# A change to a kernel

A Trainium2 kernel in Tile. Each change is traced through the code before it is run; then its result is given, and at the end why.

## The reference

~~~python
import jax, jax.numpy as jnp
from jax import lax
import numpy as np
D_MODEL = 2048
BATCH = 1
SEQ = 256
DEPTH = 1
N_META = 16
POOL_WIDTH = D_MODEL // 2
POOL_WINDOWS = (2, 4, 8, 16)
N_POOL_GROUPS = len(POOL_WINDOWS)
POOL_GROUP_DIM = POOL_WIDTH // N_POOL_GROUPS
CONV_WIDTH = D_MODEL // 2
CONV_KERNEL = 31
D_FF = 4 * D_MODEL
IN_COLS = POOL_WIDTH + 2 * CONV_WIDTH + 2 * D_MODEL
RMS_EPS = 1e-6
LN_EPS = 1e-5
kernel_name = "hybrid_pool_conformer_gated_block"
def rms_norm(x, g):
    xf = x.astype(jnp.float32)
    y = xf * lax.rsqrt(jnp.mean(xf * xf, axis=-1, keepdims=True) + RMS_EPS)
    return (y * g.astype(jnp.float32)).astype(x.dtype)
def layer_norm(x, g, b):
    xf = x.astype(jnp.float32)
    mu = jnp.mean(xf, axis=-1, keepdims=True)
    var = jnp.mean(jnp.square(xf - mu), axis=-1, keepdims=True)
    y = (xf - mu) * lax.rsqrt(var + LN_EPS)
    return (y * g.astype(jnp.float32) + b.astype(jnp.float32)).astype(x.dtype)
def causal_multiscale_pool(z, w_grp, scale):
    B, L, _ = z.shape
    zf = z.astype(jnp.float32).reshape(B, L, N_POOL_GROUPS, POOL_GROUP_DIM)
    cs = jnp.cumsum(zf, axis=1)
    pos = jnp.arange(L)
    means = []
    for g, w in enumerate(POOL_WINDOWS):
        csg = cs[:, :, g]
        lag = jnp.pad(csg[:, : L - w], ((0, 0), (w, 0), (0, 0)))
        cnt = jnp.minimum(pos + 1, w).astype(jnp.float32)[None, :, None]
        means.append((csg - lag) / cnt)
    pooled = jnp.stack(means, axis=2)
    d = (pooled - zf).astype(z.dtype)
    y = jnp.einsum('blgc,gcd->blgd', d, w_grp).reshape(B, L, POOL_WIDTH)
    return y * scale
def conformer_conv(v, gate, w_dw, b_dw, ln_g, ln_b):
    a = v * jax.nn.sigmoid(gate)
    c = lax.conv_general_dilated(
        a, w_dw[:, None, :], window_strides=(1,),
        padding=[(CONV_KERNEL - 1, 0)],
        dimension_numbers=('NWC', 'WIO', 'NWC'),
        feature_group_count=CONV_WIDTH) + b_dw
    return jax.nn.silu(layer_norm(c, ln_g, ln_b))
def setup_inputs(seed: int = 0) -> dict:
    key = jax.random.key(seed)
    ks = jax.random.split(key, 24)
    f32 = jnp.float32
    n = lambda k, shape, s: jax.random.normal(k, shape, f32) * s
    gain = lambda k, shape: 1.0 + 0.05 * jax.random.normal(k, shape, f32)
    return {
        "x": jax.random.normal(ks[0], (BATCH, SEQ, D_MODEL), f32),
        "meta": n(ks[1], (N_META, D_MODEL), 1.0),
        "g_pre_mix": gain(ks[2], (DEPTH, D_MODEL)),
        "w_in": n(ks[3], (DEPTH, D_MODEL, IN_COLS), D_MODEL ** -0.5),
        "w_pool_grp": n(ks[4], (DEPTH, N_POOL_GROUPS, POOL_GROUP_DIM, POOL_GROUP_DIM), POOL_GROUP_DIM ** -0.5),
        "pool_scale": gain(ks[5], (DEPTH, POOL_WIDTH)),
        "w_pool_out": n(ks[6], (DEPTH, POOL_WIDTH, D_MODEL), POOL_WIDTH ** -0.5),
        "w_dw": n(ks[7], (DEPTH, CONV_KERNEL, CONV_WIDTH), CONV_KERNEL ** -0.5),
        "b_dw": n(ks[8], (DEPTH, CONV_WIDTH), 0.02),
        "conv_ln_g": gain(ks[9], (DEPTH, CONV_WIDTH)),
        "conv_ln_b": n(ks[10], (DEPTH, CONV_WIDTH), 0.02),
        "w_conv_out": n(ks[11], (DEPTH, CONV_WIDTH, D_MODEL), CONV_WIDTH ** -0.5),
        "w_o": n(ks[12], (DEPTH, D_MODEL, D_MODEL), D_MODEL ** -0.5),
        "g_post_mix": gain(ks[13], (DEPTH, D_MODEL)),
        "g_pre_mlp": gain(ks[14], (DEPTH, D_MODEL)),
        "w_up": n(ks[15], (DEPTH, D_MODEL, D_FF), D_MODEL ** -0.5),
        "w_down": n(ks[16], (DEPTH, D_FF, D_MODEL), D_FF ** -0.5),
        "g_post_mlp": gain(ks[17], (DEPTH, D_MODEL)),
    }
def reference(x, meta, g_pre_mix, w_in, w_pool_grp, pool_scale, w_pool_out,
              w_dw, b_dw, conv_ln_g, conv_ln_b, w_conv_out, w_o, g_post_mix,
              g_pre_mlp, w_up, w_down, g_post_mlp):
    B = x.shape[0]
    meta_b = jnp.broadcast_to(meta[None].astype(x.dtype), (B, N_META, D_MODEL))
    h = jnp.concatenate([meta_b, x], axis=1)
    splits = np.cumsum([POOL_WIDTH, CONV_WIDTH, CONV_WIDTH, D_MODEL]).tolist()
    for l in range(DEPTH):
        u = rms_norm(h, g_pre_mix[l])
        proj = u @ w_in[l]
        z_pool, v_conv, g_conv, gate_a, gate_b = jnp.split(proj, splits, axis=-1)
        y_a = causal_multiscale_pool(z_pool, w_pool_grp[l], pool_scale[l]) @ w_pool_out[l]
        y_b = conformer_conv(v_conv, g_conv, w_dw[l], b_dw[l],
                             conv_ln_g[l], conv_ln_b[l]) @ w_conv_out[l]
        m = jax.nn.sigmoid(gate_a) * y_a + jax.nn.sigmoid(gate_b) * y_b
        h = h + rms_norm(m @ w_o[l], g_post_mix[l])
        u = rms_norm(h, g_pre_mlp[l])
        f = jnp.square(jax.nn.relu(u @ w_up[l])) @ w_down[l]
        h = h + rms_norm(f, g_post_mlp[l])
    return h[:, N_META:]
_drawn_inputs = setup_inputs
def setup_inputs(seed=0):
    import zlib
    import numpy as np
    out = dict(_drawn_inputs(seed))
    spreads = {}
    factors = {'b_dw': 3.682, 'conv_ln_b': 6.905}
    for name, (base, spread) in spreads.items():
        noise = np.random.default_rng([zlib.crc32(name.encode()), seed]).standard_normal(out[name].shape)
        drawn = base * np.exp(spread * noise) if base else spread * noise
        out[name] = __import__('jax').numpy.asarray(drawn.astype(out[name].dtype))
    for name, factor in factors.items():
        out[name] = (out[name] * factor).astype(out[name].dtype)
    return out
~~~

## The kernel

This version passes the check below. Parts that the changes do not touch are left out, as marked.

~~~python
from contextlib import ExitStack
import concourse.bass as bass
import concourse.tile as tile
from concourse import mybir
from concourse.masks import make_identity
from concourse._compat import with_exitstack
F32 = mybir.dt.float32
F32R = mybir.dt.float32r
I32 = mybir.dt.int32
AF = mybir.ActivationFunctionType
ALU = mybir.AluOpType
PSUM = bass.MemoryType.PSUM
P = 128
CK = 4
CW = 512
RMS_EPS = 1e-6
LN_EPS = 1e-5
class Plan:
# ... lines 19 to 30 stand in the diff
                before.add(self.writer[b])
        for b in writes:
            before.update(self.readers.get(b, ()))
            if b in self.writer:
                before.add(self.writer[b])
        for b in reads:
            self.readers.setdefault(b, []).append(i)
        for b in writes:
            self.writer[b] = i
            self.readers[b] = []
        before.discard(i)
        self.work.append((engine, cost, f, sorted(before), late))
    def order(self):
        n = len(self.work)
        after = [[] for _ in range(n)]
        for i, (_, _, _, before, _) in enumerate(self.work):
            for b in before:
                after[b].append(i)
        due, t = [float("inf")] * n, 0.0
        for i, (engine, cost, _, _, _) in enumerate(self.work):
            if engine == "PE":
                due[i] = t
                t += cost
        for i in reversed(range(n)):
            _, cost, _, _, late = self.work[i]
            for a in after[i]:
                due[i] = min(due[i], due[a] - cost - late - self.HOP)
# ... lines 58 to 64 stand in the diff
            e = self.work[i][0]
            return max(clock[self.SHARED.get(e, e)], free_at[i])
        for _ in range(n):
            best = None
            for e, q in queue.items():
                can = [i for i in (q[:1] if e in self.FIXED else q) if not missing[i]]
# ... lines 71 to 77 stand in the diff
            start[best] = begin(best)
            done = clock[self.SHARED.get(e, e)] = start[best] + cost
            queue[e].remove(best)
            for a in after[best]:
                hop = self.HOP if self.work[a][0] != e else 0.0
# ... lines 83 to 85 left out
        return sorted(range(n), key=lambda i: (start[i], i))
# ... lines 87 to 89 left out
class Tiles:
    def __init__(self, rooms, n):
        self.rooms, self.n, self.shape = rooms, n, rooms[0].shape
# ... lines 93 to 96 left out
def hybrid_block(ctx: ExitStack, tc: tile.TileContext, ins: dict, out: bass.AP):
# ... lines 98 to 100 left out
    T, D = x.shape
    M = meta.shape[0]
    L = M + T
    NT = T // P
    KD = D // P
# ... lines 106 to 108 left out
    NG, GD, _ = w_grp.shape
# ... lines 110 to 112 left out
    w_up = ins["w_up"][0]
    w_down = ins["w_down"][0]
    w_dw = ins["w_dw"][0]
    TAPS, CC = w_dw.shape
# ... lines 117 to 119 left out
    FF = w_up.shape[1]
    PAD = TAPS - 1 - M
    assert PAD >= 0 and KP == KC == 8
    const = ctx.enter_context(tc.tile_pool(name="const", bufs=1))
    big = ctx.enter_context(tc.tile_pool(name="big", bufs=1))
    raws = ctx.enter_context(tc.tile_pool(name="raws", bufs=3))
    parts = ctx.enter_context(tc.tile_pool(name="parts", bufs=1))
    tmp = ctx.enter_context(tc.tile_pool(name="tmp", bufs=2))
    dram = ctx.enter_context(tc.tile_pool(name="dram", bufs=1, space=bass.MemoryType.DRAM))
# ... lines 129 to 142 left out
    def flush(n=0):
        while len(late) > n:
            late.pop(0)()
    def drain(us=None):
        credit["us"] += us or 0.0
        while pending and (us is None or credit["us"] >= pending[0][0]):
# ... lines 149 to 161 left out
    def columns(w, k0, nk, c0, shape=(CK, CW)):
        ck, cw = shape
        return [(w[(k0 + kc) * P:(k0 + kc + ck) * P, c0:c0 + cw]
                 .rearrange("(k p) c -> p k c", p=P), shape) for kc in range(0, nk, ck)]
    NB = D // CW
# ... lines 167 to 171 left out
    FIRST = len(stream)
    for h in range(1, CC // HALF_CW):
        for c0 in (PW, PW + CC):
            stream += columns(w_in, 0, KD, c0 + h * HALF_CW, HALF)
    for h in range(PW // HALF_CW):
        stream += columns(w_in, 0, KD, h * HALF_CW, HALF)
    standing_chunks = set()
    for n in range(2 * D // CW):
        stream += columns(w_in, 0, KD, G0 + n * CW)
    stream.append((w_grp.rearrange("g (k p) c -> p (g k) c", p=P), (NG * GD // P, GD)))
    for w, nk in ((w_pool_out, KP), (w_conv_out, KC)):
        for n in range(NB):
            stream += columns(w, 0, nk, n * CW)
    stream += columns(w_o, CK, CK, 0) + columns(w_o, 2 * CK, CK, 0)
    UP0 = len(stream)
    PF = 2 * CW
    NP = FF // PF
    standing_chunks.update(range(len(stream), len(stream) + NB + 2))
    stream += columns(w_up, 0, KD, 0)
    stream += columns(w_up, 0, KD, CW, HALF)
    opened = []
    at = {"n": 0, "parts": 0}
    LINE = 16
    KEYS = [f"{tag}{b}" for tag in ("lo", "hi") for b in range(3)]
    ready = {}
    def part_room(key, name):
        return parts.tile([P, CK * CW + 3 * LINE], F32R, tag=key, name=name)
    for key in KEYS:
        ready[key] = part_room(key, f"{key[:2]}_{key[2]}")
    def part_tile(tag, n, standing=False):
        key = f"{tag}{n % 3}"
        room = ready.pop(key) if key in ready else part_room(key, f"{tag}_{n}")
        place = 2 if standing and tag == "hi" else 1
        shift = (place - 1 - 3 * KEYS.index(key)) % 4 * LINE
        return room[:, shift:shift + CK * CW]
    def open_chunk(loads=None):
# ... lines 208 to 214 left out
        if n < FIRST:
# ... lines 216 to 225 left out
        pieces = rows if n < FIRST else 4 if n == FIRST else 1
        k = rows // pieces
        def high(sl, cs):
            nc.scalar.copy(hi[:, sl, cs], raw[:, sl, cs])
# ... lines 230 to 238 left out
        if n == 0:
            todo[:1] = [piece(0, slice(h * HALF_CW, (h + 1) * HALF_CW)) for h in range(2)]
        opened.append((hi, lo, todo, flat))
# ... lines 242 to 248 stand in the diff
            if c < len(opened):
                split_pieces(c)
        flush()
        return opened.pop(0)[:2]
    rb = const.tile([P, L], F32, name="rb")
    nc.vector.memset(rb[:, :P], 1.0)
    ident = const.tile([P, P], F32, name="ident")
    make_identity(nc, ident)
    ones = const.tile([P, P], F32R, name="ones")
    nc.vector.tensor_copy(ones, rb[:, :P])
    warm = const.tile([P, 1], F32, name="warm")
    def warm_up(func):
        nc.scalar.activation(warm, f32(ones)[:, 0:1], func)
    const.tile([P, 8], F32, name="shift")
# ... lines 263 to 266 left out
    for name in ("g_pre_mix", "pool_scale", "b_dw", "conv_ln_g", "conv_ln_b", "g_pre_mlp"):
        cols[name] = n_cols
        n_cols += ins[name].shape[1] // P
    vecs = const.tile([P, n_cols], F32, name="vecs")
    g2 = const.tile([P, 2, L], F32, name="g2")
    def load_rows(queue, room, *names):
        rows = g2[:48, room, :P]
        n = 0
        for name in names:
            v = ins[name][0].rearrange("(k p) -> k p", p=P)
            queue.dma_start(rows[n:n + v.shape[0], :], v)
            n += v.shape[0]
        return rows, n, names[0]
    def rows_to_columns(rows, n, name):
        pv = misc_tile(f"pv_{name}")
        nc.tensor.transpose(pv[:, :n], rows[:n, :], ident[:n, :n])
# ... lines 283 to 288 left out
    RH = M * KD // P
    m_rows = big.tile([P, RH, P], F32, tag="a", name="m_rows")
# ... lines 291 to 308 left out
    ssq = const.tile([P, NT + 1, 2], F32, name="ssq")
    nc.gpsimd.memset(ssq, 1.0)
    nc.gpsimd.memset(ssq[:, NT, 1:], 0.0)
    rows_of = const.tile([P, RH, M], F32, name="rows_of")
    nc.gpsimd.memset(rows_of, 1.0)
    for sign, base in ((1, 0), (-1, KD - 1)):
        nc.gpsimd.affine_select(rows_of, rows_of, pattern=[[sign * P, RH], [-sign * KD, M]],
                                compare_op=ALU.is_ge, fill=0.0, base=base,
                                channel_multiplier=sign)
    row_ssq = const.tile([P, RH], F32, name="row_ssq")
    idle = acc_tile("idle")
    def keep_warm(n):
        for _ in range(n):
# ... lines 322 to 324 left out
        nc.scalar.activation(tmp.tile([P, P], F32, tag="junk", bufs=1, name=f"sqm_{h}"), m_rows[:, h, :], AF.Square,
                             accum_out=row_ssq[:, h:h + 1])
# ... lines 327 to 385 left out
        for n, part in enumerate(parts):
# ... lines 387 to 406 left out
        mm2_high(acc, hi, act, k, cs, first, stop=last)
# ... lines 408 to 438 left out
    def conv_tile(q):
        def first():
# ... lines 441 to 500 left out
    for k in range(KD):
# ... lines 502 to 516 left out
        squares = {6: (0, 0), 8: (1, 0)}
# ... lines 518 to 523 left out
    for _ in range(3):
# ... lines 525 to 575 left out
        def add(q):
            at_ = first_col(g + q // GK) + lo_
            def f():
                nc.vector.tensor_add(dst[:, q:q + GK, at_:], src[:, q:q + GK, at_:],
                                     src[:, q:q + GK, at_ - w:L - w])
            return f
# ... lines 582 to 668 left out
    after = []
# ... lines 670 to 682 left out
    def block(n):
        return slice(n * CW, (n + 1) * CW)
# ... lines 685 to 730 left out
        for e, key in enumerate(keys):
# ... lines 732 to 775 left out
    later = {}
    class Norm:
        def __init__(self, name):
            self.ssq = const.tile([P, NT, NB], F32, name=f"ssq_{name}")
            self.v, self.q, self.r = (const.tile([P, NT, 1], F32, name=f"{n}_{name}")
                                      for n in "vqr")
# ... lines 782 to 803 left out
    def square_of(src, norm, t, n, scale=1.0):
        junk = tmp.tile([P, CW], F32, tag="junk", bufs=1, name=f"sq_{norm}_{n}_{t}")
        nc.scalar.activation(junk, src, AF.Square, scale=scale, accum_out=norm[:, t, n:n + 1])
# ... lines 807 to 814 left out
    plan = Plan()
# ... lines 816 to 821 left out
    COLS_OF = {"P": 0, "R": 2}
    INTO = {"4": (1, 0), "2": (0, 0), "3": (0, 1), "5": (1, 1)}
# ... lines 824 to 851 left out
    for i, s in enumerate(steps):
        key = raw_key(s)
# ... lines 854 to 858 left out
        if s == "P6":
            key = block_key("P", "3")
        if key not in wanted and key not in room_at:
            wanted.append(key)
    wanted += [("U", n) for n in range(3)]
    def loads_o():
        while wanted and free_rooms:
            key = wanted[0]
# ... lines 867 to 903 left out
    def place_h1():
        later["h1"] = big.tile([P, NT, D], F32, tag="k8", bufs=2, name="h1")
# ... lines 906 to 908 left out
        plan.add("DVE", 2.22, lambda: nc.vector.tensor_add(a_, a_, b_),
                 reads=(f"raw{to}", f"raw{room}"), writes=(f"raw{to}",))
# ... lines 911 to 924 left out
        for key, last in last_use.items():
# ... lines 926 to 934 left out
        plan.add("DVE", 0.62, lambda: nc.vector.tensor_sub(dst[:, :, 1, :], src,
                                                           f32(dst[:, :, 0, :])),
                 reads=("A", name), writes=(name,))
# ... lines 938 to 944 left out
    begun = set()
    given = [0]
    gives = []
    def product_o(i):
        s = steps[i]
        q = (first_p + i) % 3
        parts_ = [f"hi{q}", f"lo{q}"]
        def add(bank, form, names, start, stop):
            begun.add(bank)
            plan.add("PE", 2.72, lambda: multiply(banks_o[bank], boxes[i], form, start, stop),
                     reads=parts_ + names, writes=(bank,))
        if s[0] == "X":
            n, kb = int(s[1]), int(s[2])
            for t in range(1 if i >= len(steps) - 2 else NT):
                bank = f"c{t}{n}"
# ... lines 960 to 962 left out
        bank = "ab"["PR".index(g)] if n in "167" else "c%d%d" % (INTO[n][0], COLS_OF[g] + INTO[n][1])
# ... lines 964 to 992 left out
    def load_g_mix():
        later["g_mix"] = g = big.tile([P, D], F32, tag="a", name="g_mix")
# ... lines 995 to 1009 left out
    last_step, made = {}, []
# ... lines 1011 to 1013 left out
    for i, s in enumerate(steps):
# ... lines 1015 to 1036 left out
        if i == max(last_step[n] for n in range(NB - 1)):
            for t in range(NT):
                plan.add("DVE", 0.4, lambda t=t: norm1.start(t), reads=(f"ssq{t}",),
                         writes=(f"v{t}",))
    assert not gives
# ... lines 1042 to 1045 left out
    def split_early(n, tag, gone):
        raw = room_of[room_at["U", n]][:, :CK * CW]
        def high():
            early[n] = both = big.tile([P, 2, CK * CW], F32R, tag=tag, name=f"parts_up{n}")
            nc.scalar.copy(both[:, 0, :], raw)
# ... lines 1051 to 1056 left out
        plan.add("DVE", 2.22, low, reads=(name, f"early{n}"), writes=(f"early{n}",))
# ... lines 1058 to 1060 left out
    h1 = later["h1"]
# ... lines 1062 to 1067 left out
    def u2_tiles(t0, n, k0, nk):
        pt = misc_tile(f"ht_{t0}_{k0}").rearrange("p (k c) -> p k c", k=nk)
        for i in range(nk):
            for t in range(n):
                nc.tensor.transpose(pt[:, i, t * P:(t + 1) * P],
                                    h1[:, t0 + t, (k0 + i) * P:(k0 + i + 1) * P], ident)
# ... lines 1074 to 1083 left out
    assert NT == 2 and NB == 4 and CK == 4
    def last_block(t):
        last_factor(og[:, t, block(NB - 1)], last_o[t], NB - 1)
    square_of(last_o[0], norm1.ssq, 0, NB - 1)
# ... lines 1088 to 1100 left out
    square_of(last_o[1], norm1.ssq, 1, NB - 1)
# ... lines 1102 to 1106 left out
    for i, f in enumerate(chain[1:]):
        f()
        low(i)
    for i in range(len(chain) - 1, CK):
# ... lines 1111 to 1116 stand in the diff
                kk = kc * CK + k
                mm2_high(acc, ups[kc][0], u2, (k, kk), slice(j * P, (j + 1) * P),
                         t == 0 and kk == 0, slice(t * P, (t + 1) * P))
    def up_low(kc):
        for k in range(CK):
            for j, acc in enumerate(accs):
# ... lines 1123 to 1134 stand in the diff
    residual(0, 3)
    late_low()
    up_high(0, 1)
    up_low(0)
# ... lines 1139 to 1144 stand in the diff
        high, low = u2_tiles(0, NT, k0, 2)
        high()
        low(0)
# ... lines 1148 to 1156 left out
    for b in range(2):
        room = big.tile([P, b * LINE + KD * T], F32R, tag=f"s{b}", name=f"forms_{b}")
        forms.append(room[:, b * LINE:].rearrange("p (f k a t) -> p f k a t", f=4, k=KH, a=2))
# ... lines 1160 to 1165 left out
    def q_room(f):
        if f == S4Q and "s4" not in later:
            later["s4"] = tmp.tile([P, CW], F32, tag="junk", bufs=1, name="s4_q")
        return (later["s4"] if f == S4Q else F_raw[:, f, :]).rearrange("p (k t) -> p k t", k=KH)
    room_of = {}
    for b, tag in enumerate("ac"):
# ... lines 1172 to 1174 left out
    banks = {"u0": acc_tile("bank_u0"), "u1": acc_tile("bank_u1")}
    Z = ("zp1", "zp2", "zq1", "zq2")
    for j in range(4):
        banks[Z[j]] = accs[j]
# ... lines 1179 to 1195 stand in the diff
    col_halves = [slice(h * HALF_CW, (h + 1) * HALF_CW) for h in range(2)]
    RAW_OF = {"P1": "B11", "P5": "B11", "P6": "B11", "P4": "B11", "P3": "B22", "P7": "B12",
              "P2": "B21", "Q1": "X1", "Q5": "X1", "Q6": "X1", "Q4": "X1", "Q3": "X4",
              "Q7": "X3", "Q2": "X2"}
    SUM_FOR = {"P6": ("B11", "B22"), "P4": ("B11", "B21"), "Q6": ("X1", "X4"), "Q4": ("X1", "X2")}
    BRINGS = {"P1": ("B11", "B12"), "Q1": ("X1", "X3"), "add:P": ("B12", "B22"),
              "add:Q": ("X3", "X4")}
    AT = {"B11": (0, 0), "B12": (0, 1), "B21": (1, 0), "B22": (1, 1),
          "Y1": (0, 0), "Y2": (1, 0), "Y3": (0, 1), "Y4": (1, 1),
          "X1": (0, 2), "X2": (1, 2), "X3": (0, 3), "X4": (1, 3)}
    def source(what, i):
# ... lines 1207 to 1229 stand in the diff
    for n, (_, _, raws_) in enumerate(uses):
        for r in raws_:
            if r not in last_use:
                to_load.append(r)
# ... lines 1234 to 1236 left out
    def load(r):
        src, (rows, width) = source(*r)
        room = room_at[r] = free_rooms.pop(0)
# ... lines 1240 to 1243 left out
    def loads():
        while to_load and free_rooms:
            load(to_load.pop(0))
# ... lines 1247 to 1249 left out
    for m_, (hi_, lo_, _, _) in enumerate(opened):
        split_at[m_] = {"hi": hi_, "lo": lo_}
    FOURTH = 3
    wide_from = 1 + products.index("P5")
    oldest = [first_n % 3, (first_n + 1) % 3, (first_n + 2) % 3]
    oldest = oldest[len(opened):] + oldest[:len(opened)]
    before = {}
    for m_ in range(len(opened), len(products)):
# ... lines 1258 to 1261 left out
        oldest.append(slot)
        before[m_] = max((e for e, q in enumerate(slots) if q == slot), default=-1)
        slots.append(slot)
    def part_of(tag, m_, standing):
        if slots[m_] != FOURTH:
            return part_tile(tag, slots[m_], standing)
        if "pair" not in later:
            later["pair"] = big.tile([P, 2, CK * CW], F32R, tag="k8", bufs=2, name="fourth_pair")
        return later["pair"][:, HALVES.index(tag), :]
    def split_raw(m_, room, names):
# ... lines 1272 to 1276 left out
        def high():
            box["hi"] = part_of("hi", m_, up).rearrange("p (k c) -> p k c", k=rows)
            nc.scalar.copy(box["hi"], raw)
# ... lines 1280 to 1283 left out
        plan.add("DVE", 2.22, low, reads=names + [f"hi{q}"], writes=(f"lo{q}",))
    def weights(m_):
        while uses and uses[0][0] <= m_:
            done = len(last_use_order) - len(uses)
            at_, what, raws_ = uses.pop(0)
            rooms = [room_at[r] for r in raws_]
            names = [f"raw{r}" for r in rooms]
            if what == "sum":
                plan.add("DVE", 2.22, lambda a_=room_of[rooms[0]][:, :CK * CW],
                         b_=room_of[rooms[1]][:, :CK * CW]: nc.vector.tensor_add(a_, a_, b_),
                         reads=names, writes=names[:1])
            elif what[:5] == "bring":
                src, (rows, _) = source(what[6:], raws_[0][1])
                plan.add("POOL", 5.5, lambda src=src, dst=room_of[rooms[0]][:, :CK * CW].rearrange(
                    "p (k c) -> p k c", k=rows): nc.gpsimd.dma_start(dst, src, accum_op=ALU.add),
                    reads=names, writes=names, late=4.0)
            else:
                split_raw(at_, rooms[0], names)
            for r in raws_:
                if last_use[r] == done:
# ... lines 1304 to 1315 stand in the diff
        nc.vector.tensor_scalar(v, v, 1.0 / D, RMS_EPS, op0=ALU.mult, op1=ALU.add)
    def root2():
        box2["q"] = tmp.tile([P, NT], F32, tag="rs", bufs=1, name="rs_q_2")
        nc.scalar.activation(box2["q"], box2["v"], AF.Sqrt)
    def diag2():
# ... lines 1321 to 1323 left out
        box2["diag"] = tmp.tile([P, T], F32R, tag="junk", bufs=1, name="diag2")
        for t in range(NT):
            nc.vector.tensor_scalar_mul(box2["diag"][:, t * P:(t + 1) * P], ident, p2[:, t:t + 1])
    def eps_of_scaled():
        nc.vector.tensor_scalar(eps2.bitcast(I32), r2.bitcast(I32), MANTISSA, ONE,
                                op0=ALU.bitwise_and, op1=ALU.bitwise_or)
        for _ in range(2):
# ... lines 1331 to 1335 left out
    def scale_u2(g):
        both_ = u2[:, g * CK:(g + 1) * CK].rearrange("p k a t -> p (k a) t")
        plan.add("DVE", 2.22, lambda: nc.vector.tensor_mul(
            both_, f32(both_), rb[:, None, :T].broadcast_to([P, 2 * CK, T])),
# ... lines 1340 to 1345 stand in the diff
                nc.scalar.copy(box[j], accs[j][:, :T])
            return f
        def total(j):
# ... lines 1349 to 1353 left out
        for j in range(2):
            plan.add("ACT", 0.28, half(j), reads=(acc_names[j],), writes=(f"t{j}",))
            plan.add("DVE", 0.35, total(j), reads=(acc_names[j], f"t{j}"), writes=(s_name,))
        rest = (h, pr, i, s_name, box)
        if "rb" in plan.writer:
# ... lines 1359 to 1364 stand in the diff
        def relu_times():
            s = box["s"]
            nc.vector.scalar_tensor_tensor(s, s, 0.0, rb[:, None, :T].broadcast_to([P, 2, T]),
# ... lines 1368 to 1370 left out
        if i == 0:
            plan.add("DVE", 0.62, relu_times, reads=(s_name, "rb"), writes=(s_name,))
# ... lines 1373 to 1381 left out
        if h == 0:
            plan.add("ACT", 0.3, lambda: nc.scalar.copy(q_(S1Q), a_(A2)),
                     reads=(s_name,), writes=(f"q1{pr}",))
            plan.add("DVE", 0.35, lambda: nc.vector.tensor_sub(q_(S3Q), a_(A1), a_(A2)),
                     reads=(s_name,), writes=(f"q3{pr}",))
        else:
            plan.add("DVE", 0.35, lambda: nc.vector.tensor_sub(q_(S1Q), q_(S1Q), a_(A2)),
                     reads=(s_name, f"q1{pr}"), writes=(f"q1{pr}",))
        if at_step[0] >= free_from(h, i - 1):
            into_forms(h, pr, i, s_name, box)
        else:
            deferred.append((h, pr, i, s_name, box))
    deferred = []
    at_step = [0]
    def free_from(h, i):
# ... lines 1397 to 1403 stand in the diff
            return box["s"].rearrange("p j (f t) -> p f j t", f=2)[:, :n]
        if h == 1:
            def a_(f):
                return box["s"][:, :, f * P:(f + 1) * P]
            plan.add("DVE", 0.35, lambda: nc.vector.scalar_tensor_tensor(
                q_room(S2Q)[:, ks], q_room(S3Q)[:, ks], -1.0, a_(A2), op0=ALU.mult,
                op1=ALU.subtract), reads=(s_name, f"q3{pr}"), writes=(f"q3{pr}",))
            plan.add("DVE", 0.35, lambda: nc.vector.tensor_add(
                q_room(S4Q)[:, ks], a_(A1), q_room(S2Q)[:, ks]),
                reads=(s_name, f"q3{pr}", "junk"), writes=(f"q4{pr}",))
        plan.add("ACT", 0.1 + 0.215 * n, lambda: nc.scalar.copy(dst(0), src()), reads=(s_name,),
                 writes=(A,))
        plan.add("DVE", 0.08 + 0.27 * n, lambda: nc.vector.tensor_sub(dst(1), src(), f32(dst(0))),
                 reads=(s_name, A), writes=(A + "l",))
# ... lines 1418 to 1424 stand in the diff
        G = forms[b]
        src = [f"{q_name}{pr}" for pr in range(2)] + ["junk"] * (q == S4Q)
        plan.add("ACT", 0.53, lambda: nc.scalar.copy(G[:, f, :, 0, :], q_room(q)),
                 reads=src, writes=(name,))
        plan.add("DVE", 0.62, lambda: nc.vector.tensor_sub(
            G[:, f, :, 1, :], q_room(q), f32(G[:, f, :, 0, :])),
            reads=src + [name], writes=(name + "l",))
    def up_done(h, pr, i, accs, acc_names):
        if i == 0:
            t, n = ((0, 1), (1, 0), (1, 1), (1, 2))[2 * h + pr]
            up_pair(h, pr, i, accs, acc_names, f"F{t}{n}", lambda: F(t, n))
        else:
            n = 4 * i + 2 * h + pr
            assert all(4 * i_ + 2 * h_ + pr_ > n - 4 for h_, pr_, i_, _, _ in deferred)
            up_pair(h, pr, i, accs, acc_names, f"s{n % 4}",
# ... lines 1440 to 1442 left out
    HALF_OF = {f"{g}{n}": h for g in "PQ" for n, h in enumerate((0, 1, 1, 1, 0, 1, 0), 1)}
    last_reader = {}
    for e, (s, i) in enumerate(steps):
        if s[0] in "PQXY":
            last_reader[HALF_OF[s] if s in HALF_OF else AT[s][0], i] = e
    def act_names(h, f):
        if f in (A1, A2):
            return [f"A{h}{pr}{l}" for pr in range(2) for l in ("", "l")]
        name = {(0, S3): "S3", (0, S1): "S1", (1, S2): "S2", (1, S4): "S4"}[h, f]
        return [name, name + "l"]
    def down(acc, box, h, f, start, stop, cs=slice(0, CW)):
        for k in range(KH):
            for n, (a_, w_) in enumerate(((0, "hi"), (0, "lo"), (1, "hi"))):
# ... lines 1456 to 1458 left out
    FORM = {"P1": (0, A1), "P2": (1, A1), "P3": (1, S4), "P4": (1, A2), "P5": (0, S1),
            "P6": (1, S2), "P7": (0, S3)}
    FORM.update({"Q" + s[1]: f for s, f in FORM.items()})
    BANK_OF = {"6": "a", "7": "a", "4": "a", "5": "b", "3": "b"}
    COL0 = {"P": 0, "Q": 2}
    GIVES = {"6": (0, 1, -1), "7": (1, 1, -1), "4": (1, 0, 1), "5": (1, 1, 1), "3": (0, 1, 1)}
    given = set()
    begun = set()
    def bank_of(s):
        return BANK_OF.get(s[1]) or f"z{s[0].lower()}{s[1]}"
    def give(bank, t, n, sign=1):
        first_ = (t, n) not in given
        given.add((t, n))
        src, dst, name = banks[bank], F(t, n), f"F{t}{n}"
# ... lines 1473 to 1477 left out
        plan.add("DVE", 0.62, f, reads=(bank, name), writes=(name,))
    def merge(dst, src, t, n, add_):
        plan.add("DVE", 0.62, lambda: add_(banks[dst], F(t, n), banks[src]),
                 reads=(src, f"F{t}{n}"), writes=(dst,))
    def half_names(m_):
        return [f"hi{slots[m_]}", f"lo{slots[m_]}"]
    def product_up(m_, s, i):
        h, pr, c = int(s[1]), "ab".index(s[2]), int(s[3])
        pair = [banks["u0"], banks["u1"]]
# ... lines 1487 to 1493 left out
        if c == 1:
            up_done(h, pr, i, pair, ("u0", "u1"))
    FIRST_BANK = {(2, 0): "zq2", (2, 1): "zq1", (3, 0): "a", (3, 1): "b"}
    LAST_BANK = {(0, 0): "zp2", (2, 0): "zq2", (2, 1): "u1", (3, 0): "u0"}
# ... lines 1498 to 1503 left out
                reads=half_names(m_) + act_names(h, f), writes=(name,))
            if h == 1 and (n, t) != (2, 0) and i == 0:
                give(name, t, n)
# ... lines 1507 to 1513 stand in the diff
        if s[1] in GIVES:
            t, n, sign = GIVES[s[1]]
            give(bank, t, n + COL0[s[0]], sign)
    def merge_sums(g):
        dst, src, held = banks[f"z{g}2"], banks[f"z{g}1"], {}
        for e, cs in enumerate(col_halves):
            def hold(e=e, cs=cs):
                held[e] = tmp.tile([P, T], F32, tag="v", bufs=5, name=f"held_{g}{e}")
                nc.scalar.copy(held[e], src[:, cs])
# ... lines 1523 to 1525 left out
            plan.add("DVE", 0.35, total, reads=(f"z{g}2", f"held{g}{e}"), writes=(f"z{g}2",))
# ... lines 1527 to 1540 left out
        return f
    q0 = (first_n - 1) % 3
    for j in range(4):
# ... lines 1544 to 1552 stand in the diff
    plan.add("ACT", 0.3, root2, reads=("v2",), writes=("q2",))
# ... lines 1554 to 1560 stand in the diff
            deferred.remove(rest)
            into_forms(*rest)
        if s == "R":
            plan.add("PE", 0.9, rows2, reads=("diag2",), writes=("b",))
            plan.add("DVE", 0.4, lambda: nc.vector.tensor_copy(rb[:, :T], banks["b"][:, :T]),
# ... lines 1566 to 1571 left out
        for w in range(m_, min(m_ + 4, len(products))):
            if before.get(w, -1) >= m_:
                break
# ... lines 1575 to 1580 stand in the diff
        if i == NP - 1 and s in ("P1", "P2"):
            ends_of["p"] -= 1
            if not ends_of["p"]:
                merge_sums("p")
        if i == NP - 2 and s in ("Q1", "Q2"):
# ... lines 1586 to 1594 stand in the diff
        if (s, i) == ("U1b1", 1):
            plan.add("DVE", 0.9, eps_of_scaled, reads=("diag2",), writes=("eps2",))
    room_g, *rooms_h, room_f = (free_rooms.pop(0) for _ in range(NT + 2))
# ... lines 1598 to 1601 left out
    for t in range(NT):
        plan.add("SP", 3.1, lambda t=t: nc.sync.dma_start(room_of[rooms_h[t]][:, :D], kept[:, t]),
                 reads=("h1",), writes=(f"raw{rooms_h[t]}",), late=2.0)
# ... lines 1605 to 1613 left out
    def sum_of_squares(t, n):
        src, name = tokens_of(t, n)
        plan.add("ACT", 0.65, lambda: square_of(src, norm3.ssq, t, n), reads=(name,),
                 writes=("junk", f"ssq{t}{n}"))
    def times_g(t, n):
        src, name = tokens_of(t, n)
        plan.add("DVE", 0.62, lambda: nc.vector.tensor_mul(
            dst_of(t, n * CW, (n + 1) * CW), src, g_mlp[:, block(n)]),
            reads=(name, f"raw{room_g}"), writes=[f"out{t}{n}"] + (
                ["q30", "q31", "S3"] if (t, n) == (0, 0) else [name] if n < 2 else [f"raw{room_f}"]))
    def before_last(t):
        sum_of_squares(t, NB - 2)
        times_g(t, NB - 2)
        plan.add("DVE", 0.4, lambda: norm3.start(t, eps2[:, t:t + 1]),
                 reads=["eps2"] + [f"ssq{t}{n}" for n in range(NB - 1)], writes=(f"v{t}",))
    for t in range(NT):
        for n in range(NB - 2):
            sum_of_squares(t, n)
            times_g(t, n)
    for e, cs in enumerate(col_halves):
        plan.add("DVE", 0.35, lambda e=e, cs=cs: nc.vector.tensor_sub(
            banks["ab"[e]][:, cs], F(1, 3)[:, cs], banks["zq1"][:, cs]), reads=("zq1", "F13"),
            writes=("ab"[e],))
    def finish_down(t, cuts, aside=None):
# ... lines 1638 to 1648 left out
        for n, (c0, c1) in enumerate(pieces):
            def f(n=n, c0=c0, c1=c1, queue=(nc.sync, nc.scalar)[(n + (aside is not None)) % 2]):
                if aside and n == 0:
                    later["aside"] = scaled_aside()
# ... lines 1653 to 1656 left out
                if aside and n == 1:
                    nc.sync.dma_start(*later["aside"])
            cols = [(c0, c1)] + [aside] * (aside is not None and n == 0)
            plan.add("DVE", 0.7, f, reads=[f"out{t}{b}" for a0, a1 in cols
# ... lines 1661 to 1679 left out
    for e, cs in enumerate(col_halves):
# ... lines 1681 to 1685 left out
        def half_done(e=e, cs=cs):
            s_ = banks["ab"[e]][:, cs]
            junk = tmp.tile([P, CW], F32, tag="junk", bufs=1, name=f"sq_last_{e}")
# ... lines 1689 to 1727 left out
~~~

## The check

Each version is built for the chip and then run in the instruction-level simulator with its race detector on. The run must end, and the outputs must be finite and agree with the reference within bounds. A version can fail by a data race, a semaphore race, a deadlock, NaN or inf, wrong values, a read of memory that it has not written, or a refusal by the build. The simulator fills memory that was never written with NaN and refuses most reads of bytes that still belong to an earlier tile. Tile gives a tile its slot at its first write; tiles of one tag take their slots in the order in which the code first writes them, while other ready work may be reordered; a deadlock over slots is found when the kernel is built.

## Change 1, to the kernel above

~~~diff
--- before.py
+++ after.py
@@ -19,12 +19,15 @@
     HOP = 0.15
     FIXED = ("PE", "SP")
     SHARED = {"POOL": "SP"}
-    def __init__(self):
+    def __init__(self, **taken):
+        self.taken = taken
         self.work = []
+        self.waits_for, self.patience = [], 0.0
         self.writer = {}
         self.readers = {}
     def add(self, engine, cost, f, reads=(), writes=(), late=0.0):
         i = len(self.work)
+        self.waits_for.append(max(self.HOP, self.patience))
         before = set()
         for b in reads:
             if b in self.writer:
@@ -58,7 +61,7 @@
         missing = [len(w[3]) for w in self.work]
         free_at = [0.0] * n
         engines = {w[0] for w in self.work}
-        clock = {self.SHARED.get(e, e): 0.0 for e in engines}
+        clock = {self.SHARED.get(e, e): self.taken.get(e, 0.0) for e in engines}
         queue = {e: [i for i in range(n) if self.work[i][0] == e] for e in sorted(engines)}
         start = [0.0] * n
         def begin(i):
@@ -71,7 +74,7 @@
                 if not can:
                     continue
                 first = min(begin(i) for i in can)
-                i = min((i for i in can if begin(i) <= first + self.HOP), key=lambda i: (due[i], i))
+                i = min((i for i in can if begin(i) <= first + self.waits_for[i]), key=lambda i: (due[i], i))
                 if best is None or begin(i) < begin(best):
                     best = i
             e, cost, _, _, late = self.work[best]
@@ -242,7 +245,40 @@
     def split_pieces(c):
         while opened[c][2]:
             opened[c][2].pop(0)()
+    NP = w_up.shape[1] // (2 * CW)
+    MADE = {i: ("P7",) + ("P6", "Q7", "Q6") * (i == 0) + ("P6",) * (i == NP - 1) for i in range(NP)}
+    PAIR = {"7": ((0, 1), (1, 1)), "6": ((0, 0), (0, 1), (1, 1))}
+    sums_of_down = {}
+    beside = []
+    def sum_of_down(i, s):
+        to = dram.tile([P, CK * CW + 3 * LINE], F32, name=f"sum_{s}_{i}")
+        to = to[:, :CK * CW].rearrange("p (k c) -> p k c", k=CK)
+        sums_of_down[s, i] = to
+        parts_ = [columns(w_down, (2 * i + h) * CK, CK, ((s[0] == "Q") * 2 + n) * CW)[0][0]
+                  for h, n in PAIR[s[1]]]
+        seven = sums_of_down.get((s[0] + "7", i))
+        if s[1] == "6" and seven is not None:
+            parts_[1:] = [seven]
+        for n, part in enumerate(parts_):
+            beside.append((to, part, {"accum_op": ALU.add} if n else {}))
+    for i, names in MADE.items():
+        for s in names:
+            sum_of_down(i, s)
+    fetched = [0, 0]
+    def beside_step():
+        n = fetched[0] - 2
+        fetched[0] += 1
+        if n < 0 or n % 2 or not beside:
+            return
+        to, part, how = beside.pop(0)
+        marks = rows_of.rearrange("p h m -> p (h m)")
+        a = fetched[1] % (RH * M // 2)
+        fetched[1] += 1
+        nc.scalar.copy(marks[:, a:a + 1], ident[:, :1])
+        nc.gpsimd.tensor_copy(marks[:, RH * M // 2 + a:RH * M // 2 + a + 1], marks[:, a:a + 1])
+        nc.gpsimd.dma_start(to, part, **how)
     def fetch(ahead=2):
+        beside_step()
         for c in range(ahead + 1):
             if c == len(opened) and at["n"] < len(stream):
                 open_chunk()
@@ -1111,6 +1147,12 @@
         low(i)
     residual(1, 0)
     accs = acc_tiles("up00")
+    ssq2 = const.tile([P, NT, NB], F32, name="ssq2")
+    squares = [(0, 0), (0, 1), (0, 2), (1, 0), (1, 1), (1, 2), (1, 3), (0, 3)]
+    def squares_h1(count):
+        for _ in range(count):
+            t, n = squares.pop(0)
+            square_of(h1[:, t, block(n)], ssq2, t, n)
     def up_high(kc, t):
         for k in range(CK):
             for j, acc in enumerate(accs):
@@ -1123,12 +1165,14 @@
                 mm2_low(acc, ups[kc][1], u2, (k, kc * CK + k), slice(j * P, (j + 1) * P))
     up_high(0, 0)
     both(u2_tiles(0, 1, 2 * CK, CK))
+    squares_h1(1)
     up_high(1, 0)
     parts_ = u2_tiles(1, 1, 0, CK)
     residual(1, 1)
     both(parts_)
     up_high(2, 0)
     both(u2_tiles(1, 1, CK, CK))
+    squares_h1(3)
     residual(1, 2)
     last_block(1)
     residual(1, 3)
@@ -1139,6 +1183,7 @@
     both(u2_tiles(1, 1, 2 * CK, CK))
     up_high(1, 1)
     up_low(1)
+    squares_h1(1)
     open_chunk()
     split_pieces(0)
     for k0 in (3 * CK, 3 * CK + 2):
@@ -1179,17 +1224,21 @@
     banks["a"] = misc_tile("bank_a")
     banks["b"] = misc_tile("bank_b")
     ov = out[0].rearrange("(t p) d -> p t d", p=P)
-    plan = Plan()
-    FIRST_PIECE = "U1a0 U1a1 U1b0 R U1b1"
-    PIECE = "U1b1"
-    PLAIN = "X3 P1 U0a0+ X1 U0a1+ X4 U0b0+ U0b1+ U1a0+ P5 add:P P6 U1a1+ P3 X2 P7 U1b0+ P4 P2"
-    BLOCKS = "P1 U0a0+ U0a1+ Q1 P5 P6 add:P P3 P7 P2 P4 Q5 U0b0+ U0b1+ Q3 Q6 add:Q U1a0+ U1a1+ Q7 U1b0+ Q2 Q4"
-    MODES = [PLAIN] + [BLOCKS] * (NP - 2)
-    LAST_PIECE = "U1b1 P1 P5 P6 add:P P3 X1 P7 P2 P4 X2 X3 X4"
+    plan = Plan(ACT=2.9, DVE=5.3)
+    FIRST = ("U1a0 U1a1 R U1b0 Q1 U1b1 U0a0+ P1 U0a1+ P2 U0b0+ U0b1+ P5 P6 U1a0+ add:P P3 P7 "
+             "Q5 P4 Q3 Q6 U1a1+ Q7 add:Q U1b0+ Q2 Q4")
+    ODD = ("U1b1 U0a0+ P1 P2 U0a1+ Q1 U0b0+ P5 P6 add:P P3 P7 U0b1+ Q5 add:Q U1a0+ P4 Q3 Q6 "
+           "U1a1+ Q7 Q2 Q4 U1b0+")
+    EVEN = ("U1b1 U0a0+ P1 Q1 U0a1+ P5 P6 P3 P2 add:P P7 U0b0+ P4 Q5 U0b1+ U1a0+ Q6 Q2 add:Q "
+            "Q3 U1a1+ Q7 U1b0+ Q4")
+    NEXT_TO_LAST = ("U1b1 P1 U0a0+ P2 Q1 P5 U0a1+ P6 add:P P3 U0b0+ P7 Q5 P4 Q3 U0b1+ Q6 "
+                    "add:Q U1a0+ Q7 U1a1+ Q2 U1b0+ U1b1+ Q4")
+    LAST = ("P1 X1 P5 P6 add:P P3 P7 P2 P4 X2 X3 X4")
+    assert not beside
     steps = []
     for i in range(NP):
-        text = ((FIRST_PIECE if i == 0 else PIECE) + " " + MODES[i] if i < NP - 1 else
-                LAST_PIECE)
+        text = (FIRST if i == 0 else LAST if i == NP - 1 else
+                NEXT_TO_LAST if i == NP - 2 else (EVEN, ODD)[i % 2])
         steps += [(s[:-1], i + 1) if s[-1] == "+" else (s, i) for s in text.split()]
     told = [s for s in steps if s[0] != "R" and s[0][:3] != "add"]
     products = [s for s, _ in told]
@@ -1207,23 +1256,39 @@
         if what[0] == "U":
             h, pr, c = int(what[1]), "ab".index(what[2]), int(what[3])
             return columns(w_up, c * HALF[0], HALF[0], i * PF + h * CW + pr * HALF_CW, HALF)[0]
+        if what[-1] == "*":
+            return sums_of_down[what[:-1], i], (CK, CW)
         h, n = AT[what]
         return columns(w_down, (i * 2 + h) * KH, KH, n * CW)[0]
+    SECOND = {"P": "B21", "Q": "X2"}
+    def made(s, i):
+        return s in MADE.get(i, ())
     def raw_of(s, i):
-        return (RAW_OF.get(s, s), i)
+        whose = s[0] + {"4": "6"}.get(s[1], s[1])
+        if s[0] in "PQ" and made(whose, i):
+            return whose + "*", i
+        return RAW_OF.get(s, s), i
+    def sum_of(s, i):
+        if s not in SUM_FOR or made(s, i) or s[1] == "4" and made(s[0] + "7", i):
+            return None
+        return [raw_of(s, i), (SUM_FOR[s][1], i)]
+    def brought(s, i):
+        if s[:3] == "add" and made(s[-1] + "7", i):
+            return raw_of(s[-1] + "4", i), SECOND[s[-1]]
+        return s in BRINGS and ((BRINGS[s][0], i), BRINGS[s][1])
     uses = []
     m_ = 0
     for s, i in steps:
         if s == "R":
             continue
         if m_ >= len(opened):
-            if s in SUM_FOR:
-                uses.append((m_, "sum", [(r, i) for r in SUM_FOR[s]]))
-            if s in RAW_OF or s[:3] != "add":
+            if sum_of(s, i):
+                uses.append((m_, "sum", sum_of(s, i)))
+            if s[:3] != "add":
                 uses.append((m_, "split", [raw_of(s, i)]))
-            if s in BRINGS:
-                to, what = BRINGS[s]
-                uses.append((m_, "bring " + what, [(to, i)]))
+            if brought(s, i):
+                to, what = brought(s, i)
+                uses.append((m_, "bring " + what, [to]))
         m_ += s[:3] != "add"
     last_use = {}
     to_load = []
@@ -1304,12 +1369,9 @@
                     free_rooms.append(room_at[r])
             loads()
     last_use_order = list(uses)
-    ssq2 = const.tile([P, NT, NB], F32, name="ssq2")
     r2, p2, eps2 = (const.tile([P, NT], F32, name=n) for n in ("r2", "p2", "eps2"))
     EXPONENT, MANTISSA, ONE = 0x7F800000, 0x007FFFFF, 0x3F800000
     box2 = {}
-    def square_h1(t, n):
-        return lambda: square_of(h1[:, t, block(n)], ssq2, t, n)
     def mean2():
         box2["v"] = v = tmp.tile([P, NT], F32, tag="tot", name="tot2")
         nc.vector.reduce_sum(v, ssq2, axis=mybir.AxisListType.X)
@@ -1340,6 +1402,7 @@
             reads=("rb",), writes=(f"u2{g // 2}",))
     def up_pair(h, pr, i, accs, acc_names, s_name, s_tile):
         box = {}
+        plan.patience = PATIENCE if (h, pr, i) in PATIENT else 0.0
         def half(j):
             def f():
                 box[j] = tmp.tile([P, T], F32, tag="v", bufs=5, name=f"half_{h}{pr}{j}_{i}")
@@ -1359,6 +1422,8 @@
             relu_squared(*rest)
         else:
             unscaled.append(rest)
+        plan.patience = 0.0
+    PATIENCE, PATIENT = 0.8, {(1, 1, NP - 1)}
     unscaled = []
     def relu_squared(h, pr, i, s_name, box):
         ks = slice(2 * pr, 2 * pr + 2)
@@ -1397,7 +1462,7 @@
         return max(last_reader.get((h_, i), -1) for h_ in range(h + 1))
     def into_forms(h, pr, i, s_name, box):
         G, A, ks = forms[h], f"A{h}{pr}", slice(2 * pr, 2 * pr + 2)
-        n = 2 if h or i == NP - 1 or "X1" in MODES[i] else 1
+        n = 2 if h or i == NP - 1 else 1
         def dst(part):
             return G[:, A1:A1 + n, ks, part, :]
         def src():
@@ -1418,7 +1483,9 @@
         if h == 0 and pr == 1:
             split_form(0, S3, "S3", S3Q, "q3")
         if h == 1 and pr == 1:
+            plan.patience = PATIENCE if (h, pr, i) in PATIENT else 0.0
             split_form(0, S1, "S1", S1Q, "q1")
+            plan.patience = 0.0
             split_form(1, S2, "S2", S2Q, "q3")
             split_form(1, S4, "S4", S4Q, "q4")
     def split_form(b, f, name, q, q_name):
@@ -1507,7 +1574,7 @@
     def product_block(m_, s, i):
         h, f = FORM[s]
         bank = bank_of(s)
-        start = s[1] in "65" or bank not in begun and bank != "zq2"
+        start = s[1] in "65" or bank not in begun
         begun.add(bank)
         plan.add("PE", 2.72, lambda: down(banks[bank], split_at[m_], h, f, start, True),
                  reads=half_names(m_) + act_names(h, f), writes=(bank,))
@@ -1544,9 +1611,8 @@
         plan.add("PE", 1.36, last_of_first(j), reads=(f"hi{q0}", f"lo{q0}"),
                  writes=(Z[j],))
     loads()
-    for t in range(NT):
-        for n in range(NB):
-            plan.add("ACT", 0.75, square_h1(t, n), reads=("h1",), writes=("junk", "ssq2"))
+    for _ in range(len(squares)):
+        plan.add("ACT", 0.75, lambda: squares_h1(1), reads=("h1",), writes=("junk", "ssq2"))
     kept = dram.tile([P, NT, D], F32, name="kept_h1")
     plan.add("SP", 6.4, lambda: nc.sync.dma_start(kept, h1), writes=("h1", "hi3", "lo3"), late=4.0)
     plan.add("DVE", 0.4, mean2, reads=("ssq2",), writes=("v2",))
@@ -1554,7 +1620,7 @@
     plan.add("DVE", 1.7, diag2, reads=("q2", "v2"), writes=("diag2",))
     for pr in range(2):
         up_done(0, pr, 0, accs[2 * pr:2 * pr + 2], Z[2 * pr:2 * pr + 2])
-    m_, ends_of = 0, {"p": 2, "q": 2}
+    m_, ends_of, ups_done = 0, {"p": 2, "q": 2}, False
     tail = len(products) - 3
     for at_step[0], (s, i) in enumerate(steps):
         for rest in [rest for rest in deferred if at_step[0] > free_from(rest[0], rest[2] - 1)]:
@@ -1575,6 +1641,11 @@
             weights(w)
         if m_ >= tail:
             break
+        if i == NP - 1 and ups_done and "merged" not in later:
+            later["merged"] = True
+            merge("u0", "zq1", 0, 3, nc.vector.tensor_sub)
+            merge("u1", "zq1", 1, 2, nc.vector.tensor_add)
+        assert s != "X1" or i < NP - 1 or "merged" in later
         {"U": product_up, "X": product_plain, "P": product_block, "Y": product_plain,
          "Q": product_block}[s[0]](m_, s, i)
         m_ += 1
@@ -1586,9 +1657,7 @@
             ends_of["q"] -= 1
             if not ends_of["q"]:
                 merge_sums("q")
-        if (s, i) == ("U1b1", NP - 1):
-            merge("u0", "zq1", 0, 3, nc.vector.tensor_sub)
-            merge("u1", "zq1", 1, 2, nc.vector.tensor_add)
+        ups_done = ups_done or (s, i) == ("U1b1", NP - 1)
         if (s, i) == ("U1b1", 0):
             for g in range(KD // CK):
                 scale_u2(g)
~~~

### Trace

1. Hunks, in order.
   - `Plan` gains `taken`, `patience` and `waits_for`, and the pick window becomes per item.
   - `sum_of_down`, `beside` and `beside_step` are new. They add DRAM tiles `sum_*`, Pool accumulating DMAs, and writes into `rows_of`.
   - `ssq2` and `squares_h1` move ahead of the plan (tag `junk`).
   - The step lists are rewritten and `FIRST` becomes a string.
   - `raw_of`, `sum_of`, `brought` and `source` learn starred raws.
   - `into_forms` loses its `MODES` test, and `product_block` loses the `zq2` exception.
   - Three squares stay in the plan, and the `u0`/`u1` merges move.

2. Plan. `clock` starts at 2.9 for ACT and 5.3 for DVE; POOL and SP map to SP at 0. The window is `first + self.waits_for[i]` with `max(self.HOP, self.patience)`, so the earliest item always qualifies and `min` is never empty. Dependencies in `before` are untouched, so the order stays topological.

3. Sums, numerically. For i=0, P7 is parts (0,1) and (1,1), which is B12+B22. P6 is B11, then `parts_[1:] = [seven]`, giving B11+B12+B22. The old path made the same: P1 brings B12 into B11, P6 adds B22, and `add:P` brings B22 into B12. Q uses column offset 2, so X3+X4 and X1+X3+X4, matching `AT`. The row index `(2 * i + h) * CK` equals the `(i * 2 + h) * KH` of `source` if KH is 4, and `AT`'s two halves of 1024 rows agree with that.

4. Are the DRAM tiles separate with `bufs=1`? Each has a distinct `name`. `Norm` makes three live `const` tiles from one generator expression, also with `bufs=1` and told apart only by name, so there, without a `tag`, the slot follows the name. The first DMA into each is a plain copy and the second is `accum_op`, issued on gpsimd. The Trainium skill ties accumulation to the Pool queue and warns that an accumulate beside another access of the same bytes loses writes unless it waits. Here both touch one Tile tile, and the copy, the add and the later load are ordered by Tile's tracking. P6's read of `seven` follows P7's two entries in `beside`.

5. `assert not beside`. Entries: 8 for i=0, 2 each for i=1..6 (12), 4 for i=7; total 24. One is popped on each even n≥0, so n must reach 46, which takes 49 calls. Each `fetch` pops one opened chunk. The printed stream has 12+8 narrow `w_in` chunks (two per column range if HALF is 8 rows), 32 gate chunks, 1 group chunk and 16 output chunks, so 69 before `w_o`. Enough on this count.

6. `rows_of` as a mark. It holds [P, 2, 16], so `marks` has 32 columns; a runs 0..15 and the second write goes to 16+a, in bounds. Operands are SBUF F32 on ACT and Pool, which is legal. Does any reader of `rows_of` come after the third `fetch`? Such a reader would see a changed mask. The readers are in lines left out. The `fetched[0] - 2` offset delays the first write, but that does not prove it. This stays open. `ident[:, :1]` is written by `make_identity` first.

7. `squares_h1`. The list has 8 entries. Calls before the plan take (0,0); then (0,1),(0,2),(1,0); then (1,1). Left: (1,2),(1,3),(0,3), and `range(len(squares))` is 3. Block (0,2) is already transposed by `u2_tiles(0, 1, 2 * CK, CK)`; `residual(1, 0)` and `residual(1, 1)` precede (1,0) and (1,1). `mean2` reads `ssq2` after all eight. Closed.

8. Does renaming to `FIRST` break a closure? `open_chunk` tests `n < FIRST`, and with a string this would raise. The last printed `open_chunk()` call is after `up_low(1)`, ahead of the assignment. In the plan, raws come through `load` and `split_raw`, neither of which printedly opens a chunk. `squares` is likewise rebound only after the loop that used the dict. No printed call fails.

9. Step lists. FIRST holds U1 of piece 0, the seven ups of piece 1 except U1b1, P1–P7 and Q1–Q7. ODD and EVEN each hold U1b1, seven ups, seven P and seven Q. NEXT_TO_LAST also holds `U1b1+`, and LAST lacks it. Complete.
   Bank `a` must see 6, 7, 4 and bank `b` 5, 3, without P and Q mixing. FIRST: a = P6 P7 P4 Q6 Q7 Q4, b = P5 P3 Q5 Q3. ODD, EVEN and NEXT_TO_LAST give the same sequences. Closed by `start = s[1] in "65"`.

10. Raws. For i=1, `sum_of("P6")` is B11 with B22; `P4` returns None, and `add:P` brings B21 into `raw_of("P4", 1)` = B11. Every list places add:P after P6 and before P4, so B11 is right for pieces 1 to 6. For i=0 the target is `P6*`, again after P6. Q in middle pieces keeps X1, X4 and X2 sums, with X3+X4 from `add:Q` before Q7. `bring` reads `raws_[0][1]`, still the piece index.
    Rooms: the heaviest point is EVEN at `add:Q`, X1, X4, X2, X3 = 4 live. At least 4 rooms exist, since the end pops `NT + 2`.

11. Forms and deferral. FIRST's last half-0 reader is Q7 at step 23 and last half-1 reader Q4 at 27. U0a1 (n=4) and U0b1 (n=5) defer until 24. U1a1 (n=6) defers until 28, just before U1b1 (n=7). At n=6 the deferred 4 and 5 exceed 2, so the assert holds. ODD frees at 21 and 23, EVEN at 22 and 24. NEXT_TO_LAST frees n=28,29 at its step 20, and n=31 at 23 finds only n=30. Closed.
    `n = 1` for i=0, h=0 leaves out A2, but half-0 forms are only A1, S1 and S3 in `FORM`, and no X runs in piece 0. Q1 at step 4 needs only A0, scaled after R.

12. Accumulators. Q gives in piece 0 start F03, F12 and F13 through `first_`. F12 is also the U1b1 tile of piece 0; U1b1 is added at step 5 and Q4 gives F12 at 27, under the same name, so plan order holds. zq1 and zq2 held up00 pair results; `up_done` reads them by name before Q1 and Q2 write. With plain X gone from piece 0, zq2 first starts at Q2, and dropping `bank != "zq2"` is then required: `bank not in begun` starts it, clearing old bits and data.

13. Merges. `ups_done` turns true at U1b1 of piece 7, then Q4 of piece 6, then P1 of piece 7 performs both merges. F03 and F12 are final by then; zq1 had its last Q1 in piece 6. The U1b1 reads of `u0` and `u1` are added earlier. X1 follows, and the new assert passes.

14. Weighing. No certain fault appears. The riskiest accesses are the accumulating DRAM sums, closed by Tile's tracking of one tile, and the marks in `rows_of`, whose last reader is not visible. The zq2 start is closed by `bank not in begun`. Forecast: the version passes.

Verdict before the run: it passes the check (chance of passing: 79 in 100).

### Result

The version passed the check. It also gave the right result on a Trainium2 chip.

## Why change 1 passed

A near version gave wrong values:

~~~text
output 0 (1, 256, 2048): relative error 8.366e-02 (under 2e-2 is asked for); farthest at (0, 250, 1436): -2.1296727657318115 for -4.008791446685791
~~~

From that version to this one (the hunks that bear on the fault; 2 others are left out):

~~~diff
--- before.py
+++ after.py
@@ -1226,13 +1226,13 @@
     ov = out[0].rearrange("(t p) d -> p t d", p=P)
     plan = Plan(ACT=2.9, DVE=5.3)
-    FIRST = ("U1a0 U1a1 R U1b0 U1b1 P1 U0a0+ Q1 U0a1+ U0b0+ P5 U0b1+ P6 P3 U1a0+ add:P P7 Q5 "
-             "P4 U1a1+ Q3 Q6 add:Q P2 Q7 U1b0+ Q2 Q4")
-    ODD = ("U1b1 P1 U0a0+ U0a1+ P5 U0b0+ P3 P6 Q1 P2 add:P U0b1+ P7 Q5 P4 Q3 add:Q Q6 Q2 "
-           "U1a0+ Q7 U1a1+ U1b0+ Q4")
-    EVEN = ("U1b1 P1 U0a0+ Q1 P5 U0a1+ P6 P3 add:P U0b0+ P7 P2 U0b1+ Q5 P4 U1a0+ Q6 Q3 add:Q "
-            "Q2 U1a1+ Q7 U1b0+ Q4")
-    NEXT_TO_LAST = ("U1b1 P1 U0a0+ Q1 U0a1+ P5 P6 P3 P7 U0b0+ add:P P2 Q5 P4 U0b1+ Q6 U1a0+ "
-                    "U1a1+ Q3 add:Q Q7 U1b0+ Q2 U1b1+ Q4")
-    LAST = ("P1 X1 P2 P5 P6 P3 add:P P7 P4 X2 X3 X4")
+    FIRST = ("U1a0 U1a1 R U1b0 Q1 U1b1 U0a0+ P1 U0a1+ P2 U0b0+ U0b1+ P5 P6 U1a0+ add:P P3 P7 "
+             "Q5 P4 Q3 Q6 U1a1+ Q7 add:Q U1b0+ Q2 Q4")
+    ODD = ("U1b1 U0a0+ P1 P2 U0a1+ Q1 U0b0+ P5 P6 add:P P3 P7 U0b1+ Q5 add:Q U1a0+ P4 Q3 Q6 "
+           "U1a1+ Q7 Q2 Q4 U1b0+")
+    EVEN = ("U1b1 U0a0+ P1 Q1 U0a1+ P5 P6 P3 P2 add:P P7 U0b0+ P4 Q5 U0b1+ U1a0+ Q6 Q2 add:Q "
+            "Q3 U1a1+ Q7 U1b0+ Q4")
+    NEXT_TO_LAST = ("U1b1 P1 U0a0+ P2 Q1 P5 U0a1+ P6 add:P P3 U0b0+ P7 Q5 P4 Q3 U0b1+ Q6 "
+                    "add:Q U1a0+ Q7 U1a1+ Q2 U1b0+ U1b1+ Q4")
+    LAST = ("P1 X1 P5 P6 add:P P3 P7 P2 P4 X2 X3 X4")
     assert not beside
     steps = []
@@ -1621,5 +1621,5 @@
     for pr in range(2):
         up_done(0, pr, 0, accs[2 * pr:2 * pr + 2], Z[2 * pr:2 * pr + 2])
-    m_, ends_of = 0, {"p": 2, "q": 2}
+    m_, ends_of, ups_done = 0, {"p": 2, "q": 2}, False
     tail = len(products) - 3
     for at_step[0], (s, i) in enumerate(steps):
@@ -1642,4 +1642,9 @@
         if m_ >= tail:
             break
+        if i == NP - 1 and ups_done and "merged" not in later:
+            later["merged"] = True
+            merge("u0", "zq1", 0, 3, nc.vector.tensor_sub)
+            merge("u1", "zq1", 1, 2, nc.vector.tensor_add)
+        assert s != "X1" or i < NP - 1 or "merged" in later
         {"U": product_up, "X": product_plain, "P": product_block, "Y": product_plain,
          "Q": product_block}[s[0]](m_, s, i)
@@ -1653,7 +1658,5 @@
             if not ends_of["q"]:
                 merge_sums("q")
-        if (s, i) == ("U1b1", NP - 1):
-            merge("u0", "zq1", 0, 3, nc.vector.tensor_sub)
-            merge("u1", "zq1", 1, 2, nc.vector.tensor_add)
+        ups_done = ups_done or (s, i) == ("U1b1", NP - 1)
         if (s, i) == ("U1b1", 0):
             for g in range(KD // CK):
~~~

The easiest place to break is the moment at which `u1` takes over the sum of tile `F12`. `GIVES["4"]` with `COL0["Q"]` makes every `Q4` give to `F(1, 2)`. `merge` forms `u1` from `F(1, 2)` and `zq1`, and `LAST_BANK` names `u1` for `(2, 1)`, that is, column block 2 of token half 1. Whatever reaches `F12` after the merge misses `u1`.

In the first kernel `U1b1` of the last piece stood in `LAST_PIECE`, so every earlier `Q4` came first. Both newer versions end `NEXT_TO_LAST` with `U1b1+ Q4`. The near version merged at `(s, i) == ("U1b1", NP - 1)`, one step before that `Q4`. The plan takes its dependencies from the order of `plan.add`, so the late give was legal and its product was lost from that tile.

The message fits: 250 is row 122 of token half 1, and 1436 is column 412 of block 2, exactly tile (1, 2). The other merge was safe there, because `Q3` and `Q6`, the givers to `F03`, precede `U1b1+`.

The passing version waits for `i == NP - 1 and ups_done`, which first holds at `P1` of `LAST`, after `Q4`; the assert on `X1` keeps the merge from coming too late. The deciding rule comes from the code.

The trace in hindsight. The forecast was right. Step 13 decided it: "F03 and F12 are final by then" is the condition that the near version broke. Step 12 is false where it says that the start works by "clearing old bits and data". The Trainium skill's PSUM page says `first_mm` clears the bits and not the data; the matmul then overwrites the elements it writes.

Recounted and right are the 24 entries and 49 calls, the three squares left, and the deferral steps 21, 23, 22, 24 and 20. Step 3 rests on an unseen KH, step 5 on an unseen HALF, and step 4 on Tile tracking the DRAM sums by tile. Step 6 left the readers of `rows_of` open; the pass and the right result on the chip settle that for this version.

To carry over. When a reordered schedule moves the step that triggers a merge of an accumulator, list every later step that still gives to a tile that the merge reads. A planner that takes dependencies from the order of the add calls keeps the wrong order faithfully.
